# A change to a kernel

A Trainium2 kernel in raw Bass. Each change is traced through the code before it is run; then its result is given, and at the end why.

## The inputs

From the reference program:

~~~python
D_MODEL = 1024
BATCH = 1
SEQ = 256
DEPTH = 1
D_MIX = D_MODEL
HEAD_DIM = 64
SB_HEADS = 8
SB_WIDTH = SB_HEADS * HEAD_DIM
SG_HEADS = 8
SG_WIDTH = SG_HEADS * HEAD_DIM
D_IN = 3 * SB_WIDTH + 2 * SG_WIDTH
CHUNK = 128
Q_BLOCK = 128
N_GROUPS = 4
EXPERTS_PER_GROUP = 8
TOP_K = 2
D_EXPERT = 512
EPS = 1e-6
D_CONV = D_MODEL
CONV_A_WIDTH = 31
D_RNN = 1536
N_RNN_HEADS = 16
RNN_HEAD_DIM = D_RNN // N_RNN_HEADS
CONV_B_WIDTH = 4
LRU_C = 8.0
D_FF = 4 * D_MODEL
SPLITS = (D_CONV, D_CONV, D_RNN, D_RNN, D_MODEL, D_MODEL)
D_IN_2 = sum(SPLITS)
_drawn_inputs = setup_inputs
def setup_inputs(seed=0):
    out = dict(first_inputs(seed))
    for name, value in second_inputs(seed + 1).items():
        if name != "x":
            out[name + "_2"] = value
    return out
def setup_inputs(seed=0):
    import zlib
    import numpy as np
    out = dict(_drawn_inputs(seed))
    spreads = {}
    factors = {'sg_norm_g': 16.353,
     'b_spatial': 3.195,
     'sb_out_norm_g': 3.114,
     'sg_out_norm_g': 4.006,
     'b_router_group': 16.848,
     'b_router_expert': 22.877,
     'g_mix_2': 4.595,
     'conv_a_b_2': 14.82,
     'ln_g_2': 57.09,
     'ln_b_2': 54.663,
     'b_rg_a_2': 28.069,
     'b_rg_x_2': 51.592,
     'g_mlp_2': 10.375,
     'g_final_2': 23.217,
     'ffn_norm_g': 4.118,
     'b_in_2': 3.745,
     'conv_b_b_2': 3.859}
    for name, (base, spread) in spreads.items():
        noise = np.random.default_rng([zlib.crc32(name.encode()), seed]).standard_normal(out[name].shape)
        drawn = base * np.exp(spread * noise) if base else spread * noise
        out[name] = __import__('jax').numpy.asarray(drawn.astype(out[name].dtype))
    for name, factor in factors.items():
        out[name] = (out[name] * factor).astype(out[name].dtype)
    return out
~~~

## The kernel

This version passes the check below. Parts that the changes do not touch are left out, as marked.

~~~python
from contextlib import ExitStack
import numpy as np
import concourse.bass as bass
from concourse import mybir
F32 = mybir.dt.float32
F32R = mybir.dt.float32r
I32 = mybir.dt.int32
ALU = mybir.AluOpType
ACT = mybir.ActivationFunctionType
AX_X = mybir.AxisListType.X
P = 128
T = 256
TT = T // P
D = 1024
KC = D // P
# ... lines 16 to 19 left out
EXPERTS = GROUPS * EXPERTS_PER_GROUP
D_EXPERT = 512
SLOTS = 32
EVEN, ODD = (1, 2, 3), (4, 5, 0)
STRIPS = P // SLOTS
PACK = 4
PACKS = EXPERTS // PACK
# ... lines 27 to 32 stand in the diff
IN1_BLOCKS = 5
IN1_ORDER = [3, 4, 2, 0, 1]
IN1_HALVES, IN1_HI = 2 * IN1_BLOCKS, 3
VUG_HALVES = 6
# ... lines 37 to 64 left out
B_COMB, B_GATE, B_DOWN, B_TURN, B_GATHER = 0, 2, 4, 6, 7
V_BIN, V_CAB, V_LNG, V_LNB, V_CBB, V_BRA, V_BRX, V_LAM = 0, 56, 64, 72, 80, 92, 104, 116
def build(nc, A, out):
    ctx = ExitStack()
    with ctx:
        def sb(name, shape, dt=F32):
            return ctx.enter_context(nc.sbuf_tensor(name, shape, dt))
        def sem(name):
            return ctx.enter_context(nc.semaphore(name))
# ... lines 74 to 76 left out
        slot = [mem[:, s * SLOT_FLOATS:(s + 1) * SLOT_FLOATS] for s in range(RING)]
# ... lines 78 to 92 left out
        X = sb("X", [P, TT, D])
        HN = sb("HN", [P, TT, KC, P])
        hn_at = nc.sbuf_base - 4 * TT * D
        HT = sb("HT", [P, KC, T])
        ht_at = nc.sbuf_base - 4 * TT * D
        ident = sb("ident", [P, P])
# ... lines 99 to 103 left out
        before = masks[:, 3, :]
        upto = masks[:, 4, :]
        maskbias = masks[:, 5, :]
        eps = sb("eps", [P, 1])
        iota_i = sb("iota_i", [P, SLOTS], I32)
        iota_s = sb("iota_s", [P, SLOTS])
        gains = sb("gains", [P, 5, KC])
        G_ATTN, G_MIX, G_FFN, G_MIX2, G_MLP2 = range(5)
        VEC = sb("VEC", [P, P])
# ... lines 113 to 118 left out
        ss = sb("ss", [P, 16])
        rstd = sb("rstd", [P, 16])
        sp8 = sb("sp8", [P, 4, RC])
        extra_row = sb("extra_row", [1, 5, 16])
        extra_i = sb("extra_i", [1, 5, 16], I32)
        order_i = sb("order_i", [1, EXPERTS + 1], I32)
        first_rank = sb("first_rank", [P, 16])
        rank_iota = sb("rank_iota", [P, SLOTS])
        PS = ctx.enter_context(nc.psum_tensor("PS", [P, 8, 512], F32))
# ... lines 128 to 139 left out
        HG = mem[:, a0 + D:a0 + 3 * D].rearrange("p (a d) -> p a d", a=TT)
        third_at = aend - 3 * SLOT_FLOATS
# ... lines 142 to 145 left out
        routed, combine, rank = c(TT, EXPERTS), c(TT, EXPERTS), c(TT, EXPERTS)
        sel, selw = c(TT, P), c(TT, P)
        XG = c(KC, P)
        CT = c(T)
# ... lines 150 to 155 stand in the diff
        UP = c(KC, PAD + T)
# ... lines 157 to 210 left out
        loaded = [sem(f"loaded{s}") for s in range(RING)]
# ... lines 212 to 218 stand in the diff
        split_norms = ("attn", "mix", "mix2", "mlp2")
# ... lines 220 to 226 left out
        consts = sem("consts")
# ... lines 228 to 235 stand in the diff
        tables_turned, tables_ready = sem("tables_turned"), sem("tables_ready")
# ... lines 237 to 245 left out
        extra_ready = sem("extra_ready")
        sel_ready, gath_ps, xg_ready = sem("sel_ready"), sem("gath_ps"), sem("xg_ready")
        ct_ps, ct_ready = sem("ct_ps"), sem("ct_ready")
# ... lines 249 to 257 stand in the diff
        z_ps, z_bank_free = sem("z_ps"), sem("z_bank_free")
# ... lines 259 to 295 left out
        L_A, L_O, L_F = 4, 6, 8
        late += [wa_d[:, :, BLOCK * n:BLOCK * (n + 1)] for n in range(2)]
        late += [wo_d[:, :, BLOCK * n:BLOCK * (n + 1)] for n in range(2)]
        for half in range(2):
            late += [w1_d[:, :, BLOCK * n:BLOCK * (n + 1)] for n in range(4 * half, 4 * half + 4)]
            late += [w2_d[:, 4 * n:4 * n + 4, :] for n in range(4 * half, 4 * half + 4)]
        LATE_UNITS, LATE_DVE = 12, 0
        U_A, U_O = 4, 8
# ... lines 304 to 337 left out
        def _(sp):
# ... lines 339 to 375 left out
            def load_expert(w, places, signals):
                for d, to, signal in zip((wg_d, wu_d), places, signals):
                    sp.dma_start(to, d[bass.ds(w, 1)].rearrange("e p n -> p (e n)")).then_inc(signal, 16)
            def load_down(w, place, signal):
                sp.dma_start(place.rearrange("p (k n) -> p k n", n=D), wd_d[bass.ds(w, 1)].rearrange("e p k n -> p (e k) n")).then_inc(signal, 16)
            first, second = ([(slot[s], loaded[s]) for s in slots] for slots in (EVEN, ODD))
            third = [(mem[:, third_at + n * SLOT_FLOATS:third_at + (n + 1) * SLOT_FLOATS], third_loaded) for n in range(3)]
            def load_gate_up(w, where):
                load_expert(w, [p for p, _ in where[0:2]], [q for _, q in where[0:2]])
            sp.wait_ge(*in1_used(3))
            sp.wait_ge(*in1_used(5))
# ... lines 387 to 393 stand in the diff
            sp.wait_ge(out1_ps, 4)
            load_gate_up(0, second)
            sp.wait_ge(out1_ps, 8)
            load_down(0, *second[2])
            sp.wait_ge(gu_done, 1)
            load_gate_up(3, second)
# ... lines 400 to 406 stand in the diff
                    load_gate_up(w, where)
                    sp.wait_ge(down_done, 2 * pair + (i - 1))
                    load_down(w, *where[2])
            def load_z(n):
                if n >= RAW:
                    sp.wait_ge(z_ps, 2 * (n - RAW + 1))
# ... lines 413 to 439 stand in the diff
                if n < 2:
# ... lines 441 to 445 left out
                rows_, width = src.shape[1], src.shape[2]
# ... lines 447 to 455 left out
            def link(ins):
                done[0] += 1
                ins.then_inc(pool_chain, 1)
                pool.wait_ge(pool_chain, done[0])
# ... lines 460 to 529 left out
        def _(act):
            done = [0]
            def link(ins):
                done[0] += 1
                ins.then_inc(act_chain, 1)
                act.wait_ge(act_chain, done[0])
            act.dma_start(gains[:, G_ATTN, :], vec(A["attn_norm_g"][0])).then_inc(gain_loaded, 16)
            def add_squares(rows_, col, scratch):
# ... lines 538 to 544 stand in the diff
                rms(name, col, TT, D)
            def split_hT(name):
                for n in range(4):
                    tt, ks = n // 2, slice(4 * (n % 2), 4 * (n % 2) + 4)
                    act.wait_ge(hT_ready, hT_count(name, n))
                    nc.scalar.activation(HT_hi[:, tt, ks, :], HT[:, ks, tt * P:(tt + 1) * P], ACT.Copy).then_inc(hT_hi_ready, 1)
# ... lines 551 to 628 left out
            def turn_combine(pack):
                act.wait_ge(ct_ps, pack + 1)
                act.wait_ge(comb_ps, 4 * pack + 1)
                nc.scalar.activation(CT, PS[:, B_GATHER, 0:T], ACT.Copy).then_inc(ct_ready, 1)
            def gate(e, i):
                act.wait_ge(gu_done, e + 1)
                nc.scalar.activation(silu[:, i % 2, :], PS[:, B_GATE + i % 2, 0:P], ACT.Silu).then_inc(silu_ready, 1)
            def hidden_turned(e, i):
                act.wait_ge(hidT_ps, e + 1)
                nc.scalar.activation(hidT[:, i % 2, :], PS[:, B_TURN, 0:P], ACT.Copy).then_inc(hidT_ready, 1)
            def collect(e, i):
                act.wait_ge(down_done, e + 1)
                for j in range(2):
# ... lines 642 to 648 stand in the diff
                gate(e + 1, 1)
                for i in range(PACK):
# ... lines 651 to 654 left out
            def split_half(n):
                act.wait_ge(raw_loaded[n % RAW], 16 * (n // RAW + 1))
# ... lines 657 to 677 stand in the diff
            for tt in range(TT):
                act.wait_ge(gained, tt + 1)
                ins = nc.scalar.activation(square, HG[:, tt, :], ACT.Square, accum_out=ss[:, 12 + tt:13 + tt])
                if tt == 0:
# ... lines 682 to 688 stand in the diff
            def take_z(n):
# ... lines 690 to 816 left out
        def _(dve):
            done = [0]
            def link(ins):
                done[0] += 1
# ... lines 821 to 827 stand in the diff
            def plain(v):
                return v.rearrange("p (q k) -> p q k", k=KC)
            def normalise(name, col):
# ... lines 831 to 837 stand in the diff
                if name == "mix":
# ... lines 839 to 841 left out
                for n in range(4):
                    tt, half = n // 2, n % 2
                    dve.wait_ge(turned, 4 * norms.index(name) + n + 1)
# ... lines 845 to 922 left out
            inverse_rms("mix", 4, 2 * TT)
# ... lines 924 to 930 stand in the diff
            lam = VEC[:, V_LAM:V_LAM + RC]
# ... lines 932 to 996 left out
            def select(first, e0, n_experts, w):
                rk, cb = rank[:, :, e0], combine[:, :, e0]
                for tt in range(TT):
                    one = sel[:, tt, 0:n_experts * SLOTS].rearrange("p (e s) -> p e s", e=n_experts)
                    two = selw[:, tt, 0:n_experts * SLOTS].rearrange("p (e s) -> p e s", e=n_experts)
                    link(nc.vector.tensor_tensor(one, rk[:, tt].unsqueeze(2).broadcast_to((P, n_experts, SLOTS)),
                                                 first.unsqueeze(1).broadcast_to((P, n_experts, SLOTS)), ALU.is_equal))
# ... lines 1004 to 1015 stand in the diff
                dve.wait_ge(silu_ready, e + 1)
                nc.vector.tensor_tensor(hid[:, i % 2, :], silu[:, i % 2, :], PS[:, B_GATE + i % 2, P:2 * P], ALU.mult).then_inc(hid_ready, 1)
            def collect(e, i):
                dve.wait_ge(down_done, e + 1)
                for j in range(2, 4):
                    ins = nc.vector.tensor_copy(Y[SLOTS * i:SLOTS * (i + 1), D_STRIP * j:D_STRIP * (j + 1)],
                                                PS[SLOTS * j:SLOTS * (j + 1), B_DOWN + i % 2, 0:D_STRIP])
                ins.then_inc(y_dve, 1)
            def add_pack(pack):
                for n in range(4):
                    half, tt = slice((n // 2) * BLOCK, (n // 2 + 1) * BLOCK), n % 2
                    dve.wait_ge(comb_ps, 4 * pack + (n + 2))
                    nc.vector.tensor_tensor(X[:, tt, half], X[:, tt, half], PS[:, B_COMB + n % 2, :], ALU.add).then_inc(comb_free, 1)
            def select_loop(base, first, e0, n_experts):
                rk, cb = rank[:, :, e0], combine[:, :, e0]
                for tt in range(TT):
                    one = sel[:, tt, 0:n_experts * SLOTS].rearrange("p (e s) -> p e s", e=n_experts)
                    nc.vector.tensor_tensor(one, rk[:, tt].unsqueeze(2).broadcast_to((P, n_experts, SLOTS)),
                                            first.unsqueeze(1).broadcast_to((P, n_experts, SLOTS)), ALU.is_equal).then_inc(sel_made, 1)
                dve.wait_ge(sel_made, base + TT)
                for tt in range(TT):
                    one = sel[:, tt, 0:n_experts * SLOTS].rearrange("p (e s) -> p e s", e=n_experts)
                    two = selw[:, tt, 0:n_experts * SLOTS].rearrange("p (e s) -> p e s", e=n_experts)
                    ins = nc.vector.tensor_tensor(two, one, cb[:, tt].unsqueeze(2).broadcast_to((P, n_experts, SLOTS)), ALU.mult)
                ins.then_inc(sel_ready, 1)
            def plan_extra_tiles():
                dve.wait_ge(count_ps, 1)
                link(nc.vector.tensor_copy(extra_f[:, 0, :], PS[0:1, B_COMB, 0:EXPERTS]))
                place_row, over_row, last_row, order_row = iota_s[0:1, :], extra_f[:, 4, :], extra_f[:, 5, 0:1], extra_f[:, 6, :]
# ... lines 1045 to 1076 stand in the diff
                link(nc.vector.memset(extra_f[:, 2, :], 1.0))
                link(nc.vector.tensor_tensor_scan(extra_f[:, 3, :], extra_f[:, 2, :], extra_f[:, 1, :], 0.0, ALU.mult, ALU.add))
# ... lines 1079 to 1086 left out
                link(nc.vector.tensor_reduce(extra_row[:, 2, :], extra_cmp[:, :, :], AX_X, ALU.max))
# ... lines 1088 to 1100 stand in the diff
                dve.wait_ge(first_ready, 1)
            def expert_pack(pack):
# ... lines 1103 to 1106 left out
                dve.wait_ge(gath_ps, 2 * pack + 2)
# ... lines 1108 to 1120 left out
            expert_pack(0)
# ... lines 1122 to 1161 stand in the diff
            inverse_rms("first", 10, TT)
# ... lines 1163 to 1165 left out
            nc.vector.tensor_tensor(ss[:, 12:14], ss[:, 12:14], r1, ALU.mult).then_inc(mix2_in, 1)
# ... lines 1167 to 1173 stand in the diff
            dve.sem_inc(z_bank_free, Z_BANKS)
# ... lines 1175 to 1331 left out
            for n in range(4):
                dve.wait_ge(w2_used, MLP_W2)
                half = slice((n % 2) * BLOCK, (n % 2 + 1) * BLOCK)
                nc.vector.tensor_copy(X[:, n // 2, half], PS[:, 2 * (n % 2) + n // 2, :]).then_inc(x4_ready, 1)
            inverse_rms("last", 0, TT)
            for tt in range(TT):
                nc.vector.scalar_tensor_tensor(fin[:, tt, :], X[:, tt, :], rstd[:, tt:tt + 1], g_last[:, :], ALU.mult, ALU.mult).then_inc(fin_ready, 1)
        @block.tensor
        def _(pe):
            def turn_rows(name):
# ... lines 1342 to 1348 stand in the diff
            def three_passes(dst, terms, start, stop):
# ... lines 1350 to 1464 left out
            def gather(pack):
                pe.wait_ge(sel_ready, pack + 1)
                pe.wait_ge(ct_ready, pack)
                for r in range(2):
# ... lines 1469 to 1473 left out
                    ins.then_inc(gath_ps, 1)
                pe.wait_ge(xg_ready, 2 * pack + 2)
# ... lines 1476 to 1501 stand in the diff
                pe.wait_ge(ct_ready, pack + 1)
                for n in range(4):
                    half, tt = n // 2, n % 2
                    pe.wait_ge(comb_free, 4 * pack + (n + 1))
                    nc.tensor.matmul(PS[:, B_COMB + n % 2, :], CT[:, tt * P:(tt + 1) * P], Y[:, half * BLOCK:(half + 1) * BLOCK],
                                     start=True, stop=True).then_inc(comb_ps, 1)
            def place(pack, i, part):
                if isinstance(pack, int) and pack == 0 and i < 3:
                    if i == 2:
                        return third_at + part * SLOT_FLOATS, (third_loaded, 16 * 3)
# ... lines 1512 to 1529 stand in the diff
                    nc.tensor.matmul(PS[:, n, :], ident[:, :], X[:, tt, half * BLOCK:(half + 1) * BLOCK], start=True, stop=False,
                                     skip_group_check=True)
            gather(0)
            pe.sem_inc(comb_ps, 1)
# ... lines 1534 to 1544 left out
            def first_ranks():
                pe.wait_ge(extra_ready, 1)
                nc.tensor.matmul(PS[:, B_COMB + 1, 0:16], ones[0:1, :], extra_row[0:1, 2, :], start=True, stop=True).then_inc(first_ps, 1)
                pe.wait_ge(first_ready, 1)
            expert_pack(0)
            with pe.Fori(1, PACKS - 1) as pack:
# ... lines 1551 to 1595 stand in the diff
                for h in range(IN2_GROUP):
# ... lines 1597 to 1712 left out
~~~

## The check

Each version is built for the chip and then run in the instruction-level simulator with its race detector on. The run must end, and the outputs must be finite and agree with the reference within bounds. A version can fail by a data race, a semaphore race, a deadlock, NaN or inf, wrong values, a read of memory that it has not written, or a refusal by the build. The simulator fills memory that was never written with NaN and refuses most reads of bytes that still belong to an earlier tile.

## Change 1, to the kernel above

~~~diff
--- before.py
+++ after.py
@@ -27,6 +27,7 @@
 F_STRIP = D_EXPERT // STRIPS
 D_STRIP = D // STRIPS
 EXTRA_MAX = 2 * T // SLOTS - 1
+OVER_AT = EXPERTS - PACK
 BLOCK = 512
 SLOT_FLOATS = KC * BLOCK
 RING = 6
@@ -150,6 +151,10 @@
         silu, hid, hidT = c(2, P), c(2, P), c(2, P)
         extra_f, extra_cmp = c(8, EXPERTS)[0:1], c(16, EXPERTS)[0:1]
         swap = c(4, TT, 1)
+        spare = HT[:, :, :].rearrange("p k t -> p (k t)")
+        over_Y, over_CT = spare[0:SLOTS, 0:D], spare[0:SLOTS, D:D + T]
+        over_X = spare[:, D + T:D + 2 * T].rearrange("p (k s) -> p k s", k=KC)
+        over_silu, over_hid, over_hidT = (spare[:, D + 2 * T + n * P:D + 2 * T + (n + 1) * P] for n in range(3))
         b2_at = 4 * SLOT_FLOATS
         c = carver(b2_at, aend)
         Z = c(ZC - KC, T)
@@ -212,7 +217,7 @@
         third_loaded = sem("third_loaded")
         gained, gained_squares, mix2_in = sem("gained"), sem("gained_squares"), sem("mix2_in")
         swapped = sem("swapped")
-        extra_loaded = [sem(f"extra_loaded{s}") for s in range(3)]
+        over_loaded = sem("over_loaded")
         raw_loaded = [sem(f"raw_loaded{s}") for s in range(RAW)]
         late_loaded = [sem(f"late_loaded{s}") for s in range(4)]
         z_hi_ready, z_rest_ready = sem("z_hi_ready"), sem("z_rest_ready")
@@ -228,8 +233,8 @@
         pool_chain, dve_chain, act_chain = sem("pool_chain"), sem("dve_chain"), sem("act_chain")
         qz_ready = sem("qz_ready")
         norms = ["attn", "mix", "ffn", "mix2", "mlp2"]
-        rms_ready = {n: sem(f"rms_ready_{n}") for n in norms + ["vg", "first", "last"]}
-        rows = {n: sem(f"rows_{n}") for n in norms}
+        rms_ready, rms_order = sem("rms_ready"), ("attn", "vg", "mix", "ffn", "first", "mix2", "mlp2", "last")
+        rows, rows_before = sem("rows"), {"attn": 0, "mix": TT, "ffn": 3 * TT, "mix2": 4 * TT, "mlp2": 5 * TT}
         turned = sem("turned")
         hT_ready = sem("hT_ready")
         wsp_turned, wspT_ready = sem("wsp_turned"), sem("wspT_ready")
@@ -249,9 +254,14 @@
         gu_done, silu_ready, hid_ready = sem("gu_done"), sem("silu_ready"), sem("hid_ready")
         hidT_ps, hidT_ready, down_done = sem("hidT_ps"), sem("hidT_ready"), sem("down_done")
         y_act, y_dve, comb_ps = sem("y_act"), sem("y_dve"), sem("comb_ps")
+        over_picked, over_sel, over_gath = sem("over_picked"), sem("over_sel"), sem("over_gath")
+        over_x_ready, over_ct = sem("over_x_ready"), sem("over_ct")
+        over_gu, over_gated, over_hid_ready = sem("over_gu"), sem("over_gated"), sem("over_hid_ready")
+        over_turned, over_hidT_ready, over_down_done = sem("over_turned"), sem("over_hidT_ready"), sem("over_down_done")
+        over_y, over_comb, over_added, over_finished = sem("over_y"), sem("over_comb"), sem("over_added"), sem("over_finished")
         moe_done, comb_free = sem("moe_done"), sem("comb_free")
         x2_ready = sem("x2_ready")
-        sel_made, first_ps, first_ready, slot_ranks = sem("sel_made"), sem("first_ps"), sem("first_ready"), sem("slot_ranks")
+        sel_made, first_ps, first_ready = sem("sel_made"), sem("first_ps"), sem("first_ready")
         tap_step, short_step = [sem(f"tap_step{i}") for i in range(2)], [sem(f"short_step{i}") for i in range(2)]
         w2_used = sem("w2_used")
         lru_square, lru_root, var_in, var_root = sem("lru_square"), sem("lru_root"), sem("var_in"), sem("var_root")
@@ -387,7 +397,7 @@
             load_gate_up(1, first)
             sp.wait_ge(*in1_used(7))
             load_down(1, *first[2])
-            sp.wait_ge(rows["mix"], 2 * TT)
+            sp.wait_ge(rows, rows_before["ffn"])
             sp.wait_ge(tables_turned, 1)
             load_gate_up(2, third)
             load_down(2, *third[2])
@@ -400,7 +410,7 @@
             sp.wait_ge(down_done, 1)
             load_down(3, *second[2])
             sp.wait_ge(extra_ready, 1)
-            with sp.Fori(2, EXPERTS // 2) as pair:
+            with sp.Fori(2, OVER_AT // 2) as pair:
                 for i, where in enumerate((first, second)):
                     w = sp.value_load(order_i[0:1, bass.ds(2 * pair + i, 1)], min_val=0, max_val=EXPERTS - 1)
                     sp.wait_ge(gu_done, 2 * pair + (i - 1))
@@ -413,27 +423,48 @@
                 h = IN2_ORDER[n]
                 sp.dma_start(z_raw(n).rearrange("p (k n) -> p k n", n=HALF),
                              w_in2[:, :, h * HALF:(h + 1) * HALF]).then_inc(raw_loaded[n % RAW], 16)
+            def placed(p):
+                return sp.value_load(order_i[0:1, p:p + 1], min_val=0, max_val=EXPERTS - 1)
+            w = placed(OVER_AT)
+            load_gate_up(w, third)
+            load_down(w, *third[2])
+            w = placed(OVER_AT + 1)
+            sp.wait_ge(gu_done, OVER_AT)
+            load_gate_up(w, second)
+            sp.wait_ge(down_done, OVER_AT)
+            load_down(w, *second[2])
+            w = placed(OVER_AT + 2)
+            load_gate_up(w, first)
+            load_down(w, *first[2])
+            def over_expert(j):
+                e = sp.value_load(extra_i[0:1, 1, bass.ds(j, 1)], min_val=0, max_val=EXPERTS - 1)
+                return sp.value_load(order_i[0:1, bass.ds(e, 1)], min_val=0, max_val=EXPERTS - 1)
+            def load_over(w):
+                load_expert(w, [p for p, _ in third[0:2]], [over_loaded, over_loaded])
+                load_down(w, third[2][0], over_loaded)
+            n_extra = sp.value_load(extra_i[0:1, 0, 0:1], min_val=0, max_val=EXTRA_MAX)
+            with sp.If(n_extra > 0):
+                w = over_expert(0)
+                again = sp.value_load(extra_i[0:1, 2, 0:1], min_val=0, max_val=1)
+                with sp.If(again < 1):
+                    sp.sem_inc(over_loaded, 3 * 16)
+                with sp.If(again > 0):
+                    sp.wait_ge(down_done, OVER_AT + 1)
+                    load_over(w)
+            w = placed(OVER_AT + 3)
+            sp.wait_ge(gu_done, OVER_AT + 2)
+            load_gate_up(w, second)
+            sp.wait_ge(down_done, OVER_AT + 2)
+            load_down(w, *second[2])
             sp.wait_ge(down_done, EXPERTS - 1)
             for n in range(RAW):
                 load_z(n)
-            def extra_weights(j):
-                e = sp.value_load(extra_i[0:1, 1, bass.ds(j, 1)], min_val=0, max_val=EXPERTS - 1)
-                w = sp.value_load(order_i[0:1, bass.ds(e, 1)], min_val=0, max_val=EXPERTS - 1)
-                again = sp.value_load(extra_i[0:1, 4, bass.ds(j, 1)], min_val=0, max_val=1)
-                with sp.If(again < 1):
-                    for part in range(3):
-                        sp.sem_inc(extra_loaded[part], 16)
-                with sp.If(again > 0):
-                    sp.wait_ge(down_done, j + EXPERTS)
-                    load_expert(w, [slot[s] for s in ODD[0:2]], extra_loaded[0:2])
-                    load_down(w, slot[ODD[2]], extra_loaded[2])
-            n_extra = sp.value_load(extra_i[0:1, 0, 0:1], min_val=0, max_val=EXTRA_MAX)
-            with sp.If(n_extra > 0):
-                extra_weights(0)
             with sp.If(n_extra > 1):
                 with sp.Fori(1, EXTRA_MAX) as j:
                     with sp.If(j < n_extra):
-                        extra_weights(j)
+                        w = over_expert(j)
+                        sp.wait_ge(over_down_done, j)
+                        load_over(w)
             for n in range(RAW, IN2_HALVES):
                 load_z(n)
             for n, src in enumerate(late):
@@ -538,7 +569,7 @@
                 link(nc.scalar.activation(scratch, rows_, ACT.Square, accum_out=ss[:, col:col + 1]))
             def rms(name, col, n, width):
                 nc.scalar.activation(rstd[:, col:col + n], ss[:, col:col + n], ACT.Sqrt, scale=1.0 / width,
-                                     bias=eps[:, :]).then_inc(rms_ready[name], 1)
+                                     bias=eps[:, :]).then_inc(rms_ready, 1)
             def row_squares(name, col):
                 for tt in range(TT):
                     add_squares(X[:, tt, :], col + tt, square)
@@ -642,7 +673,7 @@
                     ins = nc.scalar.activation(Y[SLOTS * i:SLOTS * (i + 1), D_STRIP * j:D_STRIP * (j + 1)],
                                                PS[SLOTS * j:SLOTS * (j + 1), B_DOWN + i % 2, 0:D_STRIP], ACT.Copy)
                 ins.then_inc(y_act, 1)
-            with act.Fori(0, PACKS) as pack:
+            with act.Fori(0, PACKS - 1) as pack:
                 e = PACK * pack
                 turn_combine(pack)
                 gate(e, 0)
@@ -657,21 +688,34 @@
                 if n >= HI:
                     act.wait_ge(z_ps, 2 * (n - HI + 1))
                 nc.scalar.activation(z_hi(n), z_raw(n), ACT.Copy).then_inc(z_hi_ready, 1)
+            def over_tile(j):
+                act.wait_ge(over_x_ready, j + 1)
+                nc.scalar.activation(over_CT, PS[0:SLOTS, B_GATHER, T:2 * T], ACT.Copy).then_inc(over_ct, 1)
+                act.wait_ge(over_gu, j + 1)
+                nc.scalar.activation(over_silu, PS[:, B_GATHER, 0:P], ACT.Silu).then_inc(over_gated, 1)
+                act.wait_ge(over_turned, j + 1)
+                nc.scalar.activation(over_hidT, PS[:, B_TURN, 0:P], ACT.Copy).then_inc(over_hidT_ready, 1)
+                act.wait_ge(over_down_done, j + 1)
+                for n in range(2):
+                    ins = nc.scalar.activation(over_Y[:, D_STRIP * n:D_STRIP * (n + 1)],
+                                               PS[SLOTS * n:SLOTS * (n + 1), B_GATHER, 0:D_STRIP], ACT.Copy)
+                ins.then_inc(over_y, 1)
+            act.wait_ge(extra_ready, 1)
+            n_extra = act.value_load(extra_i[0:1, 0, 0:1], min_val=0, max_val=EXTRA_MAX)
+            turn_combine(PACKS - 1)
+            for i in range(PACK):
+                gate(OVER_AT + i, i)
+                hidden_turned(OVER_AT + i, i)
+                collect(OVER_AT + i, i)
+                if i == 0:
+                    with act.If(n_extra > 0):
+                        over_tile(0)
             split_half(0)
             split_half(1)
-            def extra_tile(j):
-                turn_combine(j + PACKS)
-                gate(j + EXPERTS, 0)
-                hidden_turned(j + EXPERTS, 0)
-                collect(j + EXPERTS, 0)
-            act.wait_ge(extra_ready, 1)
-            n_extra = act.value_load(extra_i[0:1, 0, 0:1], min_val=0, max_val=EXTRA_MAX)
-            with act.If(n_extra > 0):
-                extra_tile(0)
             with act.If(n_extra > 1):
                 with act.Fori(1, EXTRA_MAX) as j:
                     with act.If(j < n_extra):
-                        extra_tile(j)
+                        over_tile(j)
             act.preload_act_table_set(SQRT_SET)
             act.wait_ge(moe_done, 1)
             row_squares("first", 10)
@@ -682,7 +726,7 @@
                     link(ins)
             ins.then_inc(gained_squares, 1)
             act.wait_ge(mix2_in, 1)
-            nc.scalar.activation(rstd[:, 12:14], ss[:, 12:14], ACT.Sqrt, scale=1.0 / D, bias=eps[:, :]).then_inc(rms_ready["mix2"], 1)
+            nc.scalar.activation(rstd[:, 12:14], ss[:, 12:14], ACT.Sqrt, scale=1.0 / D, bias=eps[:, :]).then_inc(rms_ready, 1)
             split_half(2)
             split_hT("mix2")
             split_half(3)
@@ -821,7 +865,7 @@
                 ins.then_inc(dve_chain, 1)
                 dve.wait_ge(dve_chain, done[0])
             def inverse_rms(name, col, n):
-                dve.wait_ge(rms_ready[name], 1)
+                dve.wait_ge(rms_ready, rms_order.index(name) + 1)
                 link(nc.vector.reciprocal(rstd[:, col:col + n], rstd[:, col:col + n]))
             def permuted(tt):
                 return HN[:, tt, :, :].rearrange("p k q -> p q k")
@@ -831,7 +875,7 @@
                 inverse_rms(name, col, TT)
                 for tt in range(TT):
                     nc.vector.tensor_scalar(permuted(tt), plain(X[:, tt, :]), rstd[:, col + tt:col + tt + 1], None,
-                                            ALU.mult).then_inc(rows[name], 1)
+                                            ALU.mult).then_inc(rows, 1)
             def apply_gain(name, g, free=None, credits=0):
                 if name == "attn":
                     dve.wait_ge(gain_loaded, 16)
@@ -924,7 +968,7 @@
             for tt in range(TT):
                 for half_n, src in enumerate((ao, so)):
                     nc.vector.tensor_scalar(permuted(tt)[:, 64 * half_n:64 * half_n + 64, :], plain(src[:, tt, :]),
-                                            rstd[:, 4 + 2 * half_n + tt:5 + 2 * half_n + tt], None, ALU.mult).then_inc(rows["mix"], 1)
+                                            rstd[:, 4 + 2 * half_n + tt:5 + 2 * half_n + tt], None, ALU.mult).then_inc(rows, 1)
             apply_gain("mix", G_MIX)
             rest_hT("mix")
             dve.wait_ge(tables_ready, 3)
@@ -1004,12 +1048,12 @@
                     ins = nc.vector.tensor_tensor(two, one, cb[:, tt].unsqueeze(2).broadcast_to((P, n_experts, SLOTS)), ALU.mult)
                 return ins
             select(iota_s[:, :], slice(0, PACK), PACK, None).then_inc(sel_ready, 1)
-            def take_gathered(pack, slots=P):
+            def take_gathered(pack):
                 for r in range(2):
                     dve.wait_ge(gath_ps, 2 * pack + (r + 1))
                     ks = slice(4 * r, 4 * r + 4)
-                    nc.vector.tensor_tensor(XG[:, ks, 0:slots], PS[:, B_GATHER, :].rearrange("p (k s) -> p k s", k=4)[:, :, 0:slots],
-                                            gains[:, G_FFN, ks].unsqueeze(2).broadcast_to((P, 4, slots)), ALU.mult).then_inc(xg_ready, 1)
+                    nc.vector.tensor_tensor(XG[:, ks, :], PS[:, B_GATHER, :].rearrange("p (k s) -> p k s", k=4),
+                                            gains[:, G_FFN, ks].unsqueeze(2).broadcast_to((P, 4, P)), ALU.mult).then_inc(xg_ready, 1)
             take_gathered(0)
             dve.sem_inc(comb_free, 2)
             def hidden(e, i):
@@ -1045,32 +1089,31 @@
                 link(nc.vector.tensor_scalar(over_row, extra_f[:, 0, :], float(SLOTS), None, ALU.is_gt))
                 link(nc.vector.tensor_tensor(over_row, over_row, place_row, ALU.mult))
                 link(nc.vector.tensor_reduce(last_row, over_row, AX_X, ALU.max))
-                spare = extra_f[:, 5, 1:2]
-                link(nc.vector.tensor_scalar(spare, last_row, float(PACK), float(EXPERTS), ALU.is_lt, ALU.mult))
-                link(nc.vector.tensor_tensor(last_row, last_row, spare, ALU.add))
-                link(nc.vector.tensor_scalar(last_row, last_row, float(EXPERTS - 1), None, ALU.min))
+                stay = extra_f[:, 5, 1:2]
+                link(nc.vector.tensor_scalar(stay, last_row, float(PACK), float(OVER_AT), ALU.is_lt, ALU.mult))
+                link(nc.vector.tensor_tensor(last_row, last_row, stay, ALU.max))
                 hot_row, to_last = extra_f[:, 7, :], over_row
                 link(nc.vector.tensor_scalar(hot_row, place_row, last_row, None, ALU.is_equal))
-                link(nc.vector.tensor_scalar(to_last, place_row, -1.0, float(EXPERTS - 1), ALU.mult, ALU.add))
+                link(nc.vector.tensor_scalar(to_last, place_row, -1.0, float(OVER_AT), ALU.mult, ALU.add))
                 link(nc.vector.tensor_tensor(to_last, to_last, hot_row, ALU.mult))
                 link(nc.vector.tensor_tensor(order_row, place_row, to_last, ALU.add))
-                link(nc.vector.tensor_copy(order_row[:, EXPERTS - 1:EXPERTS], last_row))
+                link(nc.vector.tensor_copy(order_row[:, OVER_AT:OVER_AT + 1], last_row))
                 nc.vector.tensor_copy(order_i[:, 0:EXPERTS], order_row)
                 link(nc.vector.tensor_copy(order_i[:, EXPERTS:EXPERTS + 1], last_row))
                 e_last = dve.value_load(order_i[0:1, EXPERTS:EXPERTS + 1], min_val=PACK, max_val=EXPERTS - 1)
                 for n, v in enumerate((rank, combine)):
                     nc.vector.tensor_copy(swap[:, 2 * n], v[:, :, bass.ds(e_last, 1)])
-                    nc.vector.tensor_copy(swap[:, 2 * n + 1], v[:, :, EXPERTS - 1:EXPERTS])
+                    nc.vector.tensor_copy(swap[:, 2 * n + 1], v[:, :, OVER_AT:OVER_AT + 1])
                 nc.vector.tensor_copy(extra_f[:, 5, 2:3], extra_f[:, 0, bass.ds(e_last, 1)])
-                nc.vector.tensor_copy(extra_f[:, 5, 3:4], extra_f[:, 0, EXPERTS - 1:EXPERTS]).then_inc(swapped, 1)
+                nc.vector.tensor_copy(extra_f[:, 5, 3:4], extra_f[:, 0, OVER_AT:OVER_AT + 1]).then_inc(swapped, 1)
                 dve.wait_ge(swapped, 1)
                 for n, v in enumerate((rank, combine)):
                     nc.vector.tensor_copy(v[:, :, bass.ds(e_last, 1)], swap[:, 2 * n + 1]).then_inc(swapped, 1)
                 nc.vector.tensor_copy(extra_f[:, 0, bass.ds(e_last, 1)], extra_f[:, 5, 3:4]).then_inc(swapped, 1)
                 dve.wait_ge(swapped, 4)
                 for n, v in enumerate((rank, combine)):
-                    nc.vector.tensor_copy(v[:, :, EXPERTS - 1:EXPERTS], swap[:, 2 * n])
-                link(nc.vector.tensor_copy(extra_f[:, 0, EXPERTS - 1:EXPERTS], extra_f[:, 5, 2:3]))
+                    nc.vector.tensor_copy(v[:, :, OVER_AT:OVER_AT + 1], swap[:, 2 * n])
+                link(nc.vector.tensor_copy(extra_f[:, 0, OVER_AT:OVER_AT + 1], extra_f[:, 5, 2:3]))
                 link(nc.vector.tensor_scalar(extra_f[:, 1, :], extra_f[:, 0, :], float(SLOTS), None, ALU.is_gt))
                 for k in range(2, T // SLOTS):
                     link(nc.vector.scalar_tensor_tensor(extra_f[:, 1, :], extra_f[:, 0, :], float(SLOTS * k), extra_f[:, 1, :], ALU.is_gt, ALU.add))
@@ -1088,13 +1131,10 @@
                 link(nc.vector.tensor_tensor(extra_row[:, 2, :], tiles, extra_row[:, 2, :], ALU.subtract))
                 link(nc.vector.tensor_scalar(extra_row[:, 2, :], extra_row[:, 2, :], 1.0, float(SLOTS), ALU.add, ALU.mult))
                 link(nc.vector.tensor_scalar(extra_row[:, 0, :], tiles, 0.0, sums[:, EXPERTS - 1:EXPERTS], ALU.mult, ALU.add))
-                is_third, is_last = extra_f[:, 2, 0:16], extra_f[:, 2, 16:32]
-                link(nc.vector.tensor_scalar(is_third, extra_row[:, 1, :], 2.0, None, ALU.is_equal))
-                link(nc.vector.tensor_scalar(is_last, extra_row[:, 1, :], float(EXPERTS - 1), None, ALU.is_equal))
-                link(nc.vector.tensor_copy(extra_row[:, 3, :], is_third))
-                link(nc.vector.tensor_tensor(is_last, is_last, is_third, ALU.add))
-                link(nc.vector.tensor_scalar(extra_row[:, 4, :], is_last, -1.0, 1.0, ALU.mult, ALU.add))
-                nc.vector.tensor_copy(extra_i[:, :, :], extra_row[:, :, :]).then_inc(extra_ready, 1)
+                elsewhere = extra_f[:, 2, 0:16]
+                link(nc.vector.tensor_scalar(elsewhere, extra_row[:, 1, :], float(OVER_AT), None, ALU.not_equal))
+                nc.vector.tensor_copy(extra_i[:, 2, :], elsewhere)
+                nc.vector.tensor_copy(extra_i[:, 0:2, :], extra_row[:, 0:2, :]).then_inc(extra_ready, 1)
             def take_first_ranks():
                 dve.wait_ge(first_ps, 1)
                 nc.vector.tensor_copy(first_rank[:, :], PS[:, B_COMB + 1, 0:16]).then_inc(first_ready, 1)
@@ -1122,40 +1162,58 @@
             with dve.Fori(1, PACKS - 1) as pack:
                 expert_pack(pack)
             n_extra = dve.value_load(extra_i[0:1, 0, 0:1], min_val=0, max_val=EXTRA_MAX)
-            def extra_select(j):
+            def over_select(j):
                 e = dve.value_load(extra_i[0:1, 1, bass.ds(j, 1)], min_val=0, max_val=EXPERTS - 1)
-                dve.wait_ge(gath_ps, 2 * j + 2 * PACKS)
-                dve.wait_ge(ct_ps, j + PACKS)
-                nc.vector.tensor_scalar(rank_iota[:, :], iota_s[:, :], first_rank[:, bass.ds(j, 1)], None, ALU.add).then_inc(slot_ranks, 1)
-                dve.wait_ge(slot_ranks, j + 1)
-                select_loop(TT * j + TT * (PACKS - 1), rank_iota[:, :], bass.ds(e, 1), 1)
-            def extra_outputs(j):
-                hidden(j + EXPERTS, 0)
-                collect(j + EXPERTS, 0)
-                add_pack(j + PACKS)
-            dve.wait_ge(gath_ps, 2 * PACKS)
-            dve.wait_ge(ct_ps, PACKS)
-            link(nc.vector.memset(sel, 0.0))
-            link(nc.vector.memset(selw, 0.0))
+                if isinstance(j, int):
+                    dve.wait_ge(gath_ps, 2 * PACKS)
+                    dve.wait_ge(ct_ps, PACKS)
+                else:
+                    dve.wait_ge(over_gath, j)
+                nc.vector.tensor_scalar(rank_iota[:, :], iota_s[:, :], first_rank[:, bass.ds(j, 1)], None, ALU.add).then_inc(over_picked, 1)
+                dve.wait_ge(over_picked, 2 * j + 1)
+                one, two = sel[:, :, 0:SLOTS], selw[:, :, 0:SLOTS]
+                nc.vector.tensor_tensor(one, rank[:, :, bass.ds(e, 1)].broadcast_to((P, TT, SLOTS)),
+                                        rank_iota[:, :].unsqueeze(1).broadcast_to((P, TT, SLOTS)), ALU.is_equal).then_inc(over_picked, 1)
+                dve.wait_ge(over_picked, 2 * j + 2)
+                nc.vector.tensor_tensor(two, one, combine[:, :, bass.ds(e, 1)].broadcast_to((P, TT, SLOTS)),
+                                        ALU.mult).then_inc(over_sel, 1)
+            def over_hidden(j):
+                dve.wait_ge(over_gath, j + 1)
+                nc.vector.tensor_tensor(over_X, PS[:, B_GATHER, 0:KC * SLOTS].rearrange("p (k s) -> p k s", k=KC),
+                                        gains[:, G_FFN, :].unsqueeze(2).broadcast_to((P, KC, SLOTS)), ALU.mult).then_inc(over_x_ready, 1)
+                dve.wait_ge(over_gated, j + 1)
+                nc.vector.tensor_tensor(over_hid, over_silu, PS[:, B_GATHER, P:2 * P], ALU.mult).then_inc(over_hid_ready, 1)
+            def over_outputs(j):
+                dve.wait_ge(over_down_done, j + 1)
+                for n in range(2, 4):
+                    ins = nc.vector.tensor_copy(over_Y[:, D_STRIP * n:D_STRIP * (n + 1)],
+                                                PS[SLOTS * n:SLOTS * (n + 1), B_GATHER, 0:D_STRIP])
+                ins.then_inc(over_y, 1)
+                for n in range(4):
+                    half, tt = slice((n // 2) * BLOCK, (n // 2 + 1) * BLOCK), n % 2
+                    dve.wait_ge(over_comb, 4 * j + (n + 1))
+                    nc.vector.tensor_tensor(X[:, tt, half], X[:, tt, half], PS[:, B_COMB + n % 2, :], ALU.add).then_inc(over_added, 1)
+                dve.wait_ge(over_added, 4 * j + 4)
+                dve.sem_inc(over_finished, 1)
+            with dve.If(n_extra > 0):
+                over_select(0)
             for i in range(PACK):
-                hidden(EXPERTS - PACK + i, i)
-                if i == 2:
-                    with dve.If(n_extra > 0):
-                        take_gathered(PACKS, SLOTS)
-                collect(EXPERTS - PACK + i, i)
+                hidden(OVER_AT + i, i)
                 if i == 1:
                     with dve.If(n_extra > 0):
-                        extra_select(0)
+                        over_outputs(0)
+                collect(OVER_AT + i, i)
+                if i == 0:
+                    with dve.If(n_extra > 0):
+                        over_hidden(0)
             add_pack(PACKS - 1)
-            with dve.If(n_extra > 0):
-                extra_outputs(0)
+            dve.wait_ge(comb_free, 4 * PACKS + 2)
             with dve.If(n_extra > 1):
                 with dve.Fori(1, EXTRA_MAX) as j:
                     with dve.If(j < n_extra):
-                        extra_select(j)
-                        take_gathered(j + PACKS, SLOTS)
-                        extra_outputs(j)
-            dve.wait_ge(comb_free, 4 * n_extra + (4 * PACKS + 2))
+                        over_select(j)
+                        over_hidden(j)
+                        over_outputs(j)
             dve.sem_inc(moe_done, 1)
             for tt in range(TT):
                 nc.vector.tensor_tensor(HG[:, tt, :], X[:, tt, :], g_first[:, :], ALU.mult).then_inc(gained, 1)
@@ -1167,7 +1225,7 @@
             inverse_rms("mix2", 12, TT)
             link(nc.vector.tensor_tensor(r2, r2, r1, ALU.mult))
             for tt in range(TT):
-                nc.vector.tensor_scalar(permuted(tt), plain(HG[:, tt, :]), rstd[:, 12 + tt:13 + tt], None, ALU.mult).then_inc(rows["mix2"], 1)
+                nc.vector.tensor_scalar(permuted(tt), plain(HG[:, tt, :]), rstd[:, 12 + tt:13 + tt], None, ALU.mult).then_inc(rows, 1)
             for tt in range(TT):
                 nc.vector.tensor_scalar(X[:, tt, :], HG[:, tt, :], rstd[:, 10 + tt:11 + tt], None, ALU.mult).then_inc(x2_ready, 1)
             apply_gain("mix2", G_MIX2)
@@ -1342,7 +1400,7 @@
                 for n in range(4):
                     tt, half = n // 2, n % 2
                     if n % 2 == 0:
-                        pe.wait_ge(rows[name], (tt + 1) * (2 if name == "mix" else 1))
+                        pe.wait_ge(rows, rows_before[name] + (tt + 1) * (2 if name == "mix" else 1))
                     for k in range(4):
                         ins = nc.tensor.transpose(PS[:, 4 + n, k * P:(k + 1) * P], HN[:, tt, 4 * half + k, :], ident[:, :])
                     ins.then_inc(turned, 1)
@@ -1476,26 +1534,25 @@
                 for tt in range(TT):
                     ins = nc.tensor.transpose(PS[:, B_GATHER, tt * P:(tt + 1) * P], selw[:, tt, :], ident[:, :])
                 ins.then_inc(ct_ps, 1)
-            def gate_up(at, i):
+            def gate_up(at, bank, xg, done):
                 w = mem[:, at:at + 2 * SLOT_FLOATS].rearrange("p (w k n) -> p w k n", w=2, k=KC)
                 for k in range(KC):
                     for j in range(STRIPS):
-                        ins = nc.tensor.matmul(PS[SLOTS * j:SLOTS * (j + 1), B_GATE + i % 2, 0:2 * F_STRIP].rearrange("p (w n) -> p w n", w=2),
-                                               XG[:, k, SLOTS * i:SLOTS * (i + 1)], w[:, :, k, F_STRIP * j:F_STRIP * (j + 1)],
+                        ins = nc.tensor.matmul(PS[SLOTS * j:SLOTS * (j + 1), bank, 0:2 * F_STRIP].rearrange("p (w n) -> p w n", w=2),
+                                               xg[:, k, :], w[:, :, k, F_STRIP * j:F_STRIP * (j + 1)],
                                                start=k == 0, stop=k == KC - 1, tile_position=(0, SLOTS * j))
-                ins.then_inc(gu_done, 1)
+                ins.then_inc(done, 1)
             def turn_hidden(e, i):
                 pe.wait_ge(hid_ready, e + 1)
                 nc.tensor.transpose(PS[:, B_TURN, 0:P], hid[:, i % 2, :], ident[:, :]).then_inc(hidT_ps, 1)
-            def down(e, at, i):
-                pe.wait_ge(hidT_ready, e + 1)
+            def down(at, bank, hT, done):
                 w = mem[:, at:at + SLOT_FLOATS].rearrange("p (k n) -> p k n", n=D)
                 for k in range(STRIPS):
                     for j in range(STRIPS):
-                        ins = nc.tensor.matmul(PS[SLOTS * j:SLOTS * (j + 1), B_DOWN + i % 2, 0:D_STRIP],
-                                               hidT[:, i % 2, SLOTS * k:SLOTS * (k + 1)], w[:, k, D_STRIP * j:D_STRIP * (j + 1)],
+                        ins = nc.tensor.matmul(PS[SLOTS * j:SLOTS * (j + 1), bank, 0:D_STRIP],
+                                               hT[:, SLOTS * k:SLOTS * (k + 1)], w[:, k, D_STRIP * j:D_STRIP * (j + 1)],
                                                start=k == 0, stop=k == STRIPS - 1, tile_position=(0, SLOTS * j))
-                ins.then_inc(down_done, 1)
+                ins.then_inc(done, 1)
             def combine_pack(pack, y_count):
                 pe.wait_ge(y_act, y_count)
                 pe.wait_ge(y_dve, y_count)
@@ -1512,18 +1569,23 @@
                     s = (ODD, EVEN)[i][part]
                     return s * SLOT_FLOATS, (loaded[s], 32 + 16 * (s == 0))
                 s = (EVEN, ODD)[i % 2][part]
+                if isinstance(pack, int) and pack == PACKS - 1 and i % 2 == 0:
+                    if i == 0:
+                        return third_at + part * SLOT_FLOATS, (third_loaded, 16 * 6)
+                    return s * SLOT_FLOATS, (loaded[s], 32 * pack + 16)
                 return s * SLOT_FLOATS, (loaded[s], 32 * pack + 16 * ((i + 1) // 2 + 1 + (s == 0)))
             def expert_gate_up(pack, i):
                 if i == 0:
                     pe.wait_ge(xg_ready, 2 * pack + 2)
                 for part in range(2):
                     pe.wait_ge(*place(pack, i, part)[1])
-                gate_up(place(pack, i, 0)[0], i)
+                gate_up(place(pack, i, 0)[0], B_GATE + i % 2, XG[:, :, SLOTS * i:SLOTS * (i + 1)], gu_done)
             def expert_down(pack, i):
                 turn_hidden(PACK * pack + i, i)
                 at, come = place(pack, i, 2)
                 pe.wait_ge(*come)
-                down(PACK * pack + i, at, i)
+                pe.wait_ge(hidT_ready, PACK * pack + (i + 1))
+                down(at, B_DOWN + i % 2, hidT[:, i % 2, :], down_done)
             def residual_first():
                 for n in range(4):
                     half, tt = n // 2, n % 2
@@ -1551,45 +1613,60 @@
                 expert_pack(pack)
             pe.wait_ge(extra_ready, 1)
             n_extra = pe.value_load(extra_i[0:1, 0, 0:1], min_val=0, max_val=EXTRA_MAX)
-            def in_third(j):
-                return pe.value_load(extra_i[0:1, 3, bass.ds(j, 1)], min_val=0, max_val=1)
-            def extra_gate_up(j):
-                third = in_third(j)
-                for part in range(2):
-                    pe.wait_ge(extra_loaded[part], 16 * j + 16)
-                pe.wait_ge(xg_ready, 2 * j + (2 * PACKS + 2))
-                with pe.If(third > 0):
-                    gate_up(third_at, 0)
-                with pe.If(third < 1):
-                    gate_up(ODD[0] * SLOT_FLOATS, 0)
-            def extra_down(j):
-                third = in_third(j)
-                turn_hidden(j + EXPERTS, 0)
-                pe.wait_ge(extra_loaded[2], 16 * j + 16)
-                with pe.If(third > 0):
-                    down(j + EXPERTS, third_at + 2 * SLOT_FLOATS, 0)
-                with pe.If(third < 1):
-                    down(j + EXPERTS, ODD[2] * SLOT_FLOATS, 0)
-                combine_pack(j + PACKS, j + (EXPERTS + 1))
+            def over_gate_up(j):
+                pe.wait_ge(over_sel, j + 1)
+                if isinstance(j, int):
+                    pe.wait_ge(xg_ready, 2 * PACKS)
+                    pe.wait_ge(ct_ready, PACKS)
+                else:
+                    pe.wait_ge(over_y, 2 * j)
+                for k in range(KC):
+                    for tt in range(TT):
+                        ins = nc.tensor.matmul(PS[:, B_GATHER, k * SLOTS:(k + 1) * SLOTS], HN[:, tt, k, :], sel[:, tt, 0:SLOTS],
+                                               start=tt == 0, stop=tt == TT - 1)
+                for tt in range(TT):
+                    ins = nc.tensor.transpose(PS[0:SLOTS, B_GATHER, T + tt * P:T + (tt + 1) * P], selw[:, tt, 0:SLOTS], ident[:, :])
+                ins.then_inc(over_gath, 1)
+                pe.wait_ge(over_loaded, 3 * 16 * j + 3 * 16)
+                pe.wait_ge(over_x_ready, j + 1)
+                pe.wait_ge(over_ct, j + 1)
+                gate_up(third_at, B_GATHER, over_X, over_gu)
+            def over_down(j):
+                pe.wait_ge(over_hid_ready, j + 1)
+                nc.tensor.transpose(PS[:, B_TURN, 0:P], over_hid, ident[:, :]).then_inc(over_turned, 1)
+                pe.wait_ge(over_hidT_ready, j + 1)
+                down(third_at + 2 * SLOT_FLOATS, B_GATHER, over_hidT, over_down_done)
+            def over_combine(j):
+                pe.wait_ge(over_y, 2 * j + 2)
+                pe.wait_ge(comb_free, 4 * (PACKS - 1 if isinstance(j, int) else PACKS) + 2)
+                for n in range(4):
+                    half, tt = n // 2, n % 2
+                    if n >= 2 or not isinstance(j, int):
+                        pe.wait_ge(over_added, 4 * j + (n - 1))
+                    nc.tensor.matmul(PS[:, B_COMB + n % 2, :], over_CT[:, tt * P:(tt + 1) * P], over_Y[:, half * BLOCK:(half + 1) * BLOCK],
+                                     start=True, stop=True).then_inc(over_comb, 1)
+                if isinstance(j, int):
+                    pe.wait_ge(over_finished, 1)
             expert_gate_up(PACKS - 1, 0)
-            for i in range(PACK):
-                if i == 2:
-                    with pe.If(n_extra > 0):
-                        gather(PACKS)
-                if i + 1 < PACK:
-                    expert_gate_up(PACKS - 1, i + 1)
+            expert_down(PACKS - 1, 0)
+            with pe.If(n_extra > 0):
+                over_gate_up(0)
+            expert_gate_up(PACKS - 1, 1)
+            with pe.If(n_extra > 0):
+                over_down(0)
+            expert_down(PACKS - 1, 1)
+            with pe.If(n_extra > 0):
+                over_combine(0)
+            for i in range(2, PACK):
+                expert_gate_up(PACKS - 1, i)
                 expert_down(PACKS - 1, i)
-            with pe.If(n_extra > 0):
-                extra_gate_up(0)
             combine_pack(PACKS - 1, EXPERTS)
-            with pe.If(n_extra > 0):
-                extra_down(0)
             with pe.If(n_extra > 1):
                 with pe.Fori(1, EXTRA_MAX) as j:
                     with pe.If(j < n_extra):
-                        gather(j + PACKS)
-                        extra_gate_up(j)
-                        extra_down(j)
+                        over_gate_up(j)
+                        over_down(j)
+                        over_combine(j)
             turn_rows("mix2")
             pe.wait_ge(hT_rest_ready, split_count("mix2", 3))
             def z_round(r, after_lru):
~~~

### Trace

1. The diff in order.
- OVER_AT = 28. Seven `over_*` views are cut from HT.
- `extra_loaded[3]` becomes `over_loaded`. `rms_ready` and `rows` become single semaphores. Fifteen `over_*` semaphores are added and `slot_ranks` goes.
- SP: the pair loop ends at 14. Places 28 to 31 are loaded by hand (third, ODD, EVEN, ODD), with extra tile 0 before place 31.
- ACT: the loop ends at pack 6. Pack 7 is unrolled with `over_tile(0)` after place 28.
- DVE: the hot expert is swapped to 28. `extra_i` row 2 becomes "elsewhere". `over_select`, `over_hidden` and `over_outputs` are new.
- PE: `gate_up` and `down` are parametrised, and pack 7 runs without look-ahead. `over_gate_up`, `over_down` and `over_combine` use banks 7, 6, 0 and 1.

2. HT views. HT holds KC*T = 2048 floats per partition. The views end at 1024 + 512 + 384 = 1920, so they fit. over_Y is [32,1024], over_CT [32,256], over_X [128,8,32], and the rest are 128 wide. Could HT still be live? The first write follows `over_gath`, long after PE used HT for "ffn". Its next filling is mix2, after `turn_rows("mix2")` on PE. Carves at `ht_at` are left out.

3. `rows`. attn gives 2, mix 4 (total 6), ffn 2 (8), mix2 2 (10). The bases 0, 2, 6, 8, 10 match. Mix waits for 2+2 and 2+4, and SP waits for 6. All increments come from DVE in queue order.

4. `rms_ready`. All increments are on ACT. The printed order is first, then mix2, and DVE waits for 5 and 6. The order attn, vg, mix, ffn lies in lines left out. DVE is the consumer at each stage; since all increments are on ACT, one count serves.

5. Weight counts. Slot 4: expert 0 at 32, 3 at 48, 5 at 64, 29 at 48+13*16 = 256, 31 at 272. `place` gives 224+32 = 256 and 224+48 = 272; slot 0 is 16 higher. EVEN: 1 at 32, 4 at 48, 26 at 224, 30 at 240, and the new line gives 32*7+16 = 240. Third: 48 for expert 2, then 96 for place 28, and `16 * 6` is 96. Three DMAs share `third_loaded`, but only the full total is awaited.

6. Overwrites by SP. Place 28 goes to third after the last trip saw down_done 26, so expert 2 is finished. Place 29 waits gu_done 28 and down_done 28. Place 30 needs 26 finished, and 28 covers that. The over load waits down_done 29, when place 28 has left third. Place 31 waits 30 and 30. Raw z waits 31, which frees EVEN. Later tiles wait `over_down_done, j`.

7. Planning. With last = 31: stay = 0, last = 31, order[31] = 31-3 = 28, order[28] = 31. With last < 4: stay = 28, max = 28, no swap. rank, combine and counts swap 28 with e_last behind `swapped` 1 and 4. Is `again` right? Row 2 is 1 when tile 0's expert is not 28, and SP loads it. Otherwise third already holds place 28 and SP adds 48. Tiles j>=1 are always loaded. The first copy into `extra_i` carries no increment, but the next one on DVE does, and the queue is strict FIFO. Rows 3 and 4 have no reader left.

8. Could tile 0 deadlock? PE: gate 28, down 28, over_gate_up, gate 29, over_down, down 29, over_combine. ACT: 28 complete, over_tile(0) complete, gate 29. DVE: over_select, 28 complete, over_hidden, hidden 29, over_outputs, collect 29. over_sel 1 needs gath_ps 16 and ct_ps 8, from the gather of pack 7. over_gath leads to over_x_ready, over_ct, over_gu, over_gated and over_hid_ready. PE needs nothing for gate 29 but weights, then reaches over_down. over_down_done lets ACT finish and run gate 29; DVE hidden 29 follows, PE down 29, then over_combine feeds DVE. No cycle appears. SP's over load needs only down_done 29, which precedes it on PE.

9. Bank 7. PE waits xg_ready 16 and ct_ready 8 before rewriting it. Gather fills columns 0..255, and the transposes fill 256..511 on partitions 0..31. DVE reads first, and ACT starts after over_x_ready, so their reads do not meet. gate_up waits for both. ACT reads the gate half, then DVE after `over_gated` reads the up half; down follows over_hid_ready. At the output ACT reads quadrants 0 and 1, DVE 2 and 3. The Trainium skill's PSUM page has different quadrants of one bank run clean together. The next tile waits over_y 2j.

10. over_y takes one increment from each of two engines. Can one engine satisfy 2j+2 alone? Neither reaches tile j+1 before over_down_done j+2, which PE issues after that wait. Only the full sum passes.

11. Banks 6, 0 and 1. Bank 6: hidT_ready 29 was awaited in down 28, and over_hidT_ready 1 precedes turn 29. Banks 0 and 1: comb_free 2+28 = 30 shows pack 6 drained. n=2,3 wait over_added 1, 2. over_finished 1 then follows over_added 4 before pack 7 combines. For j=1 PE waits comb_free 34, then over_added 3, 4, 5, 6; the banks' last adds of tile 0 are 3 and 4.

12. X sums on DVE. The Trainium skill's VectorE page warns that same-engine read-after-write needs a wait. Tile 0's adds come through comb_free 30 and over_comb. Pack 7 adds after over_added 4. The loop adds after comb_free 34. moe_done follows over_added 4j+4.

13. Expert buffers without look-ahead. Down 30 into bank 4 waits hid_ready 31 and hidT_ready 31; both engines' collect(28) precede those. Gate 30 follows hid_ready 29 and 30.

14. sel and rank_iota. over_picked reaches 2j+1, then 2j+2, between the dependent instructions. The rewrite of sel waits over_gath j. The removed memsets are not needed, since only columns 0:SLOTS are read. K=32 operands over_CT and over_Y both start at partition 0. The over_Y copies shift by whole quadrants, as collect's do.

15. Semaphores. Removed: 7+4+2+1 = 14; added: 15. Net one more. The total is not printed, and 256 exist per core.

16. Weighing. No race, cycle or bad count was found in the printed lines. The riskiest new access is pack 7's combine over banks 0 and 1 after tile 0, closed by `pe.wait_ge(over_finished, 1)`. Left over are unseen users of HT's bytes and the semaphore total. The forecast is that it passes.

Verdict before the run: it passes the check (chance of passing: 77 in 100).

### Result

The version passed the check. It also gave the right result on a Trainium2 chip.

## Why change 1 passed

A near version failed with a data race:

~~~text
PsumBankConflict: PSUM bank conflict (core 0): Activation READ(PS) and the earlier DVE READ(PS) both use PSUM bank 7, partitions 0-31, and nothing orders them: the earlier instruction is DVE instruction #338 and engine Activation is only synchronized with DVE instructions through #335.
Prior Instruction I-1955 : DVE TensorTensor wait:S[over_gath]>=1 out=[dt.float32@HT_set+1280:[[2048, 128], [1, 256]]] in=[dt.float32@PS_set+3584:[[4096, 128], [1, 256]], dt.float32@gains_set+16:[[40, 128], [1, 8], [0, 32]]] op=AluOpType.mult  update:S[over_x_ready]++1
[cut]
~~~

From that version to this one:

~~~diff
--- before.py
+++ after.py
@@ -690,5 +690,5 @@
                 nc.scalar.activation(z_hi(n), z_raw(n), ACT.Copy).then_inc(z_hi_ready, 1)
             def over_tile(j):
-                act.wait_ge(over_gath, j + 1)
+                act.wait_ge(over_x_ready, j + 1)
                 nc.scalar.activation(over_CT, PS[0:SLOTS, B_GATHER, T:2 * T], ACT.Copy).then_inc(over_ct, 1)
                 act.wait_ge(over_gu, j + 1)
~~~

The place most easily broken is bank 7, `B_GATHER`, just after the extra tile's gather. DVE's `over_hidden` reads columns 0 to 255 on all partitions into `over_X`, and ACT's `over_tile` copies columns 256 to 511 of partitions 0-31 into `over_CT`. The columns are disjoint, but bank and quadrant are shared.

The line `act.wait_ge(over_x_ready, j + 1)` orders them, because `over_x_ready` is incremented by the DVE read itself. PE then waits for both `over_x_ready` and `over_ct` before it writes the bank again.

The near version waited on `over_gath` instead. That released both readers at once, since DVE waits for the same count. Its message names the pair: an Activation READ and DVE instruction #338, I-1955, whose input starts at 3584 = 7 * 512 and whose output starts at HT offset 1280 = D + T. ACT was synchronized with DVE only through #335.

The deciding rule is in the Trainium skill's PSUM page: two different engines may not access one bank and 32-partition quadrant together, reads against reads included. The message applies the same rule. The near version's behaviour on the chip was not run; this version also gave the right result there.

The trace in hindsight. The forecast was right. Step 9 decided it: "DVE reads first, and ACT starts after over_x_ready". One count is false, in step 1: "Seven `over_*` views are cut from HT". There are six: over_Y, over_CT, over_X, over_silu, over_hid and over_hidT; `spare` is the whole of HT. Nothing rested on it. Recounting bears out 1920 of 2048 floats, the semaphore change of 14 removed against 15 added, and the counts 256, 240, 96, 30 and 34. Steps 2 and 4 leaned on left-out lines (the carves at `ht_at`, the order of attn, vg, mix and ffn), and step 15 lacked the semaphore total. The passing build and check settle that total, and found no conflict in the other two on the tested input.

To carry over. When two engines read different columns of one PSUM bank after a shared producer, check that one engine's wait is on the other's completed read wherever their partitions share a quadrant; a wait on the producer alone does not separate them.
